# A change to a kernel

A Trainium2 kernel in raw Bass. Each change is traced through the code before it is run; then its result is given, and at the end why.

## The inputs

From the reference program:

~~~python
D_MODEL = 2048
BATCH = 1
SEQ = 256
DEPTH = 1
CHUNK = 64
Q_BLOCK = 128
D_MIX = D_MODEL
HGRN_WIDTH = D_MIX // 2
HGRN_DK = 128
HGRN_HEADS = HGRN_WIDTH // HGRN_DK
HGRN_DV = HGRN_WIDTH // HGRN_HEADS
FOX_WIDTH = D_MIX - HGRN_WIDTH
FOX_HEAD_DIM = 128
FOX_HEADS = FOX_WIDTH // FOX_HEAD_DIM
D_FF = ((8 * D_MODEL // 3 + 255) // 256) * 256
CONV_WIDTH = 3
EPS = 1e-6
FOX_GATE_BIAS_OFFSET = 2.0
IN_SIZES = (HGRN_HEADS * HGRN_DK, HGRN_HEADS * HGRN_DK, HGRN_WIDTH, HGRN_WIDTH,
            FOX_WIDTH, FOX_WIDTH, FOX_WIDTH, FOX_HEADS)
D_IN = sum(IN_SIZES)
DEPTH_2 = 2
N_MEM = 256
N_A_LAYERS = DEPTH_2 // 2
N_B_LAYERS = DEPTH_2 - N_A_LAYERS
HEAD_DIM = 128
MIX_WIDTH = D_MODEL
MEM_HEADS = 4
MEM_WIDTH = MEM_HEADS * HEAD_DIM
BRANCH_WIDTH = MIX_WIDTH - MEM_WIDTH
POOL_WINDOWS = (2, 4, 8, 16)
N_POOL_GROUPS = len(POOL_WINDOWS)
POOL_GROUP = BRANCH_WIDTH // N_POOL_GROUPS
MOBA_HEADS = BRANCH_WIDTH // HEAD_DIM
MOBA_BLOCK = 256
MOBA_TOPK = 3
Q_CHUNK = 64
def setup_inputs(seed=0):
    out = dict(first_inputs(seed))
    for name, value in second_inputs(seed + 1).items():
        if name != "x":
            out[name + "_2"] = value
    return out
def setup_inputs(seed=0):
    import zlib
    import numpy as np
    out = dict(_drawn_inputs(seed))
    spreads = {}
    factors = {'norm1_gain': 2.711,
     'hgrn_norm_gain': 6.517,
     'fox_gate_bias': 3.856,
     'norm2_gain': 4.063,
     'ffn_conv_b': 6.037,
     'final_norm_gain': 2.738,
     'mem_2': 3.74,
     'w_mem_kv_2': 3.602,
     'pool_scale_2': 8.0}
    for name, (base, spread) in spreads.items():
        noise = np.random.default_rng([zlib.crc32(name.encode()), seed]).standard_normal(out[name].shape)
        drawn = base * np.exp(spread * noise) if base else spread * noise
        out[name] = __import__('jax').numpy.asarray(drawn.astype(out[name].dtype))
    for name, factor in factors.items():
        out[name] = (out[name] * factor).astype(out[name].dtype)
    return out
~~~

## The kernel

This version passes the check below. Parts that the changes do not touch are left out, as marked.

~~~python
import concourse.bass as bass
from concourse import mybir
from contextlib import ExitStack
F32 = mybir.dt.float32
F32R = mybir.dt.float32r
U32 = mybir.dt.uint32
ALU = mybir.AluOpType
ACT = mybir.ActivationFunctionType
AX = mybir.AxisListType
P = 128
TOK = 256
TT = TOK // P
D = 2048
KT = D // P
HG = 1024
# ... lines 16 to 19 left out
FB = DFF // P
HB = FB // 2
BR = 1536
BB = BR // P
MH = 4
# ... lines 25 to 32 left out
SLOT = 2048
ds = bass.ds
# ... lines 35 to 41 left out
def program(nc, A):
    ctx = ExitStack()
    with ctx:
        def sb(name, shape, dt=F32):
            return ctx.enter_context(nc.sbuf_tensor(name, shape, dt))
        def sem(name):
            return ctx.enter_context(nc.semaphore(name))
# ... lines 49 to 54 left out
        colv = sb("colv", [P, 321])
        convp = sb("convp", [P, FB, 4])
        convc = sb("convc", [P, 2, 4])
        epsr = sb("epsr", [P, 1])
# ... lines 59 to 70 left out
        fwraw = sb("fwraw", [P, KT, HH])
        base = (nc.sbuf_base + 31) // 32 * 32
        ctx.enter_context(nc.sbuf_tensor("fence", [P, 200 * 256], F32))
        K = 1024
# ... lines 75 to 104 stand in the diff
        ablk = flat.rearrange("p (b t) -> p b t", t=TOK)
        sflat = scr[:, :, :].rearrange("p s n -> p (s n)")
        sblk = sflat.rearrange("p (b t) -> p b t", t=TOK)
        rflat = arena[:, :, :]
        G = ctx.enter_context(nc.psum_tensor("G", [P, 4, 512], F32))
        SB = ctx.enter_context(nc.psum_tensor("SB", [P, 2, 512], F32))
        TB = ctx.enter_context(nc.psum_tensor("TB", [P, 512], F32))
        OB = ctx.enter_context(nc.psum_tensor("OB", [P, 512], F32))
        XP = [SB[:, 0, :], SB[:, 1, :], TB[:, :], OB[:, :]]
# ... lines 114 to 116 left out
        pair_free = [sem("pair_free0"), sem("pair_free1")]
# ... lines 118 to 123 left out
        lb_exp = sem("lb_exp")
        stored, reloaded, out_stored = sem("stored"), sem("reloaded"), sem("out_stored")
        n_mean, n_xc, n_sq, n_stat = sem("n_mean"), sem("n_xc"), sem("n_sq"), sem("n_stat")
        n_ln, n_rstd, n_y, n_b, n_hi, n_lo = (sem("n_ln"), sem("n_rstd"), sem("n_y"), sem("n_b"),
                                              sem("n_hi"), sem("n_lo"))
        fw_loaded, fb_loaded, fw_hi, fw_lo = sem("fw_loaded"), sem("fb_loaded"), sem("fw_hi"), sem("fw_lo")
        fg_done, fg_seq, fg_act, fw_zero = sem("fg_done"), sem("fg_seq"), sem("fg_act"), sem("fw_zero")
        f_hi, f_lo = sem("f_hi"), sem("f_lo")
        g_sig, g_seq, g_ln, g_act = sem("g_sig"), sem("g_seq"), sem("g_ln"), sem("g_act")
        r_a, r_kt, r_attn, r_kv, r_state, r_o, r_oev = (sem("r_a"), sem("r_kt"), sem("r_attn"),
# ... lines 134 to 141 stand in the diff
        silu_done, p_seq, p_hi, p_lo = sem("silu_done"), sem("p_seq"), sem("p_hi"), sem("p_lo")
        pm_h, pm_l = sem("pm_hi"), sem("pm_lo")
        o_t, o_sb = sem("o_t"), sem("o_sb")
        q_scaled = sem("q_scaled")
# ... lines 146 to 151 stand in the diff
            v = kview(w)
            def source(i, j):
                return v[:, (j % 2) * 8:(j % 2) * 8 + 8, ds(i * cols_of_body + (col + (j // 2) * 256), 256)]
# ... lines 155 to 177 left out
            return [(j % 2, [(k, b // PG * PG + k) for k in range(PG)], P, 0, True, True)]
        phases = {}
        at_ = [(0, 0)]
# ... lines 181 to 187 stand in the diff
        add("in_qf", 4, std(A["w_in"], 0), act_ops)
        add("in_i", 2, std(A["w_in"], 2 * HG), act_ops, form="B")
        add("in_gqk", 6, std(A["w_in"], 3 * HG), act_ops)
        add("in_v", 2, std(A["w_in"], 6 * HG), act_ops, form="B")
# ... lines 192 to 213 left out
        def sp_phase(eng, name):
            p = phases[name]
            def body(i):
                for j in range(p.tpb):
# ... lines 218 to 220 left out
                    dst = sized(raw, j % 4, p.size).rearrange("p (t n) -> p t n", t=src.shape[1])
                    eng.dma_start(dst, src).then_inc(raw_loaded[j % 4], 16)
            loop(eng, p.bodies, body, p.name == "pool")
        def loop(eng, n, body, unroll=False):
# ... lines 225 to 230 left out
        def splits(eng, act, p, i, first, count=None):
# ... lines 232 to 242 left out
        def cut_phase(eng, act, name, evict, between=None):
            p = phases[name]
            def body(i, nxt, ni):
                if between is not None:
                    splits(eng, act, p, i, 2, 1)
                    between(4 * i)
                    splits(eng, act, p, i, 3, 1)
                    between(4 * i + 1)
                    evict(i, 0)
                    splits(eng, act, nxt, ni, 0, 1)
                    between(4 * i + 2)
                    splits(eng, act, nxt, ni, 1, 1)
                    between(4 * i + 3)
                    evict(i, 1)
                    return
                splits(eng, act, p, i, p.tpc)
                evict(i, 0)
                if nxt is not None:
                    splits(eng, act, nxt, ni, 0)
                evict(i, 1)
            if p.bodies > 1:
                loop(eng, p.bodies - 1, lambda i: body(i, p, i + 1), p.name == "pool" or between is not None)
            body(p.bodies - 1, follow.get(name), 0)
        def no_evict(i, cb):
# ... lines 267 to 273 stand in the diff
                    eng.wait_ge(lo_ready, i * p.tpb + (p.tile0 + j + 1))
                    if norm is not None:
                        eng.wait_ge(n_lo, 4 * norm + 2 + 2 * (j % 2))
# ... lines 277 to 279 left out
                    if j % p.tpc == 0:
                        tile_wait(eng, pair_free[cb], i + p.chunk0 // 2)
                    if name.startswith("down") and j < 2:
                        half = int(name[-1])
                        eng.wait_ge(h_lo, HB // 2 * half + (6 if j == 0 else 11))
                    last = None
                    for b, ks, width, col, first, final in p.mats(i, j):
                        bank = 2 * cb + b
                        for q, (kt, k) in enumerate(ks):
# ... lines 289 to 303 stand in the diff
            loop(eng, p.bodies, body, p.name == "pool" or between is not None)
        def chunk_wait(eng, p, i, cb):
            eng.wait_ge(tile_used, i * p.tpb + (p.tile0 + (cb + 1) * p.tpc))
        def left_wait(eng, p, i, cb):
            eng.wait_ge(pair_free[cb], i + (p.chunk0 // 2 + 1))
        def copy_evict(eng, name, block0):
# ... lines 310 to 336 stand in the diff
                    if norm >= 3:
                        sum_quarter(eng, xres[:, ds(i * 4, 4), :], i, n_sumx)
                    else:
                        eng.wait_ge(n_sq, i + (4 * norm + 1))
                        sum_quarter(eng, SQUARES[norm][:, ds(i * 4, 4), :], i, n_sums)
            return evict
        def phase_over(eng, name):
            n = phases[name].end[1] // 2
            eng.wait_ge(pair_free[0], n)
            eng.wait_ge(pair_free[1], n)
        NORMS = {0: (0, None, normt), 1: (16, None, normt), 2: (32, None, xres), 3: (48, 80, xres), 4: (64, 96, xres)}
# ... lines 348 to 352 left out
        def quarter(t, q):
            return t[:, 4 * q:4 * q + 4, :]
        def pe_norm(eng, u):
            if u >= 3:
                for q in range(4):
                    eng.wait_ge(n_sumx, 4 * (u - 3) + q + 1)
                    last = eng.matmul(OB[:, 0:TOK], meanw[:, :], part[:, q, :], start=q == 0, stop=q == 3)
                last.then_inc(n_mean, 1)
            if u in (1, 2):
                for q in range(4):
                    eng.wait_ge(n_sums, 4 * (u - 1) + q + 1)
                    last = eng.matmul(TB[:, 0:TOK], meanw[:, :], part[:, q, :], start=q == 0, stop=q == 3)
                last.then_inc(n_stat, 1)
                return
            for k in range(KT):
                if k % 4 == 0:
                    eng.wait_ge(n_sq, 4 * u + k // 4 + 1)
                last = eng.matmul(TB[:, 0:TOK], meanw[:, :], normt[:, k, :], start=k == 0, stop=k == KT - 1)
# ... lines 371 to 376 left out
        def squares_evict(eng, name, u):
            p = phases[name]
            def evict(i, cb):
                if cb:
                    left_wait(eng, p, i, 0)
                    left_wait(eng, p, i, 1)
                    eng.activation(SQUARES[u][:, ds(i * 4, 4), :], xres[:, ds(i * 4, 4), :], ACT.Square).then_inc(n_sq, 1)
# ... lines 384 to 389 left out
        def act_norm_out(eng, u, split=True, quarters=(0, 4)):
            gain, bias, dst = NORMS[u]
# ... lines 392 to 398 left out
        def pool_norm_bias(eng, u):
            gain, bias, dst = NORMS[u]
# ... lines 401 to 405 left out
        def dve_norm(eng, u, split=True, quarters=(0, 5)):
# ... lines 407 to 438 left out
        def pe_heads(eng, H, first=0, end=None):
# ... lines 440 to 480 left out
        def act_heads(eng, H, first=0, end=None):
            for step in range(first, H.n + 2 if end is None else end):
                h = step
                if h < H.n:
# ... lines 485 to 488 left out
                    for qt in range(TT):
                        nk = P * (qt + 1) if H.causal else TOK
                        ins = eng.activation(H.p[h % 2][:, qt, 0:nk], SB[:, g % 2, qt * TOK:qt * TOK + nk], ACT.Exp,
                                             bias=nmax[:, g % 2, qt:qt + 1], accum_out=psumr[:, g % 2, qt:qt + 1])
# ... lines 493 to 508 left out
        def dve_heads(eng, H, first=0, end=None):
            def maxima(h):
                if h < H.n:
                    g = H.first + h
                    eng.wait_ge(s_sc, g + 1)
                    if g >= 2:
                        eng.wait_ge(s_exp, g - 1)
                    for qt in range(TT):
                        nk = P * (qt + 1) if H.causal else TOK
                        ins = eng.tensor_reduce(nmax[:, g % 2, qt:qt + 1], SB[:, g % 2, qt * TOK:qt * TOK + nk],
                                                AX.X, ALU.max, negate=True)
                    ins.then_inc(s_mx, 1)
            def probabilities(h):
                if 0 <= h < H.n:
                    g = H.first + h
                    eng.wait_ge(s_exp, g + 1)
                    eng.reciprocal(pinv[:, g % 2, :], psumr[:, g % 2, :]).then_inc(s_inv, 1)
                    eng.wait_ge(s_inv, g + 1)
                    for qt in range(TT):
                        nk = P * (qt + 1) if H.causal else TOK
                        pr = H.p[h % 2][:, qt, 0:nk]
                        ins = eng.tensor_scalar(pr, pr, pinv[:, g % 2, qt:qt + 1], None, ALU.mult)
                    ins.then_inc(s_p, 1)
            for step in range(first, H.n + 2 if end is None else end):
                probabilities(step - 1)
                maxima(step)
                h = step - 2
                if 0 <= h < H.n:
                    g = H.first + h
                    eng.wait_ge(s_o, g + 1)
                    if H.out0 is None:
                        eng.tensor_copy(H.q(h), OB[:, 0:256]).then_inc(s_tmp, 1)
                        continue
                    if h >= 1:
                        eng.wait_ge(s_lo, H.cut + h)
                    if H.gate is None:
                        ins = eng.tensor_copy(rstd[:, :], OB[:, 0:256])
                    else:
                        ins = eng.tensor_tensor(rstd[:, :], OB[:, 0:256], H.gate(h), ALU.mult)
                    ins.then_inc(s_tmp, 1)
                    eng.wait_ge(s_hi, H.cut + h + 1)
                    eng.tensor_tensor(al[:, H.out0 + h, :], rstd[:, :], ah[:, H.out0 + h, :].bitcast(F32),
                                      ALU.subtract).then_inc(s_lo, 1)
        def tok_v(t):
            return lambda h, kt: t[:, kt, h * P:(h + 1) * P]
        slot_tok = lambda s, n: rflat[:, s, :].rearrange("p (a n) -> p a n", a=2)
        fox = Heads(0, HH, lambda h: ablk[:, 32 + h, :], lambda h: ablk[:, 40 + h, :], tok_v(slot_tok(6, HG)),
                    True, None, ringscr[:, 0:SLOT], forget=True)
# ... lines 557 to 563 stand in the diff
                        False, BB, flat[:, SLOT:2 * SLOT], gate=lambda h: ablk[:, 52 + h, :], cut=0)
        vshared = flat[:, 12 * TOK:24 * TOK].rearrange("p (a n) -> p a n", a=2)
        moba = Heads(12, BB, lambda h: ablk[:, 24 + h, :], lambda h: ablk[:, h, :], tok_v(vshared),
                     True, None, flat[:, 48 * TOK:48 * TOK + SLOT])
# ... lines 568 to 572 left out
        T = [scr[:, s, :] for s in range(4)]
        V_TOK = slot_tok(2, HG)
# ... lines 575 to 579 left out
        QD, KE, GS, OUT = rflat[:, 0, :], rflat[:, 1, :], rflat[:, 3, :], rflat[:, 0, :]
# ... lines 581 to 602 left out
        def _(pool):
            count = [0]
            def link(ins):
                count[0] += 1
                ins.then_inc(pool_seq, 1)
                pool.wait_ge(pool_seq, count[0])
# ... lines 609 to 645 left out
        def _(pe):
# ... lines 647 to 689 left out
            def recur(step):
# ... lines 691 to 711 left out
                if 0 <= h < HH:
# ... lines 713 to 716 left out
                    for t in range(TT):
                        pe.matmul(G[:, 3, t * P:(t + 1) * P], V_TOK[:, t, h * P:(h + 1) * P],
                                  attn_sb[h % 2][:, t * P:(t + 1) * P], start=True, stop=False)
                        for n in range(max(1, 2 * t), 2 * t + 2):
                            c = slice(n * CHUNK, (n + 1) * CHUNK)
                            last = pe.matmul(G[:, 3, c], state[h % 2][:, n - 1, :], head(QD, h)[:, c],
# ... lines 723 to 761 left out
            for t in range(TT):
                for q in range(4):
# ... lines 764 to 768 left out
                    for k in range(4):
                        last = pe.transpose(G[:, n % 4, k * P:(k + 1) * P], xres[:, 4 * q + k, t * P:(t + 1) * P], ident[:, :])
                    last.then_inc(o_t, 1)
        @block.scalar
        def _(act):
            splits(act, True, order[0], 0, 0)
            for g in range(8):
                act.wait_ge(in_t, g + 1)
                act.activation(memh[:, 2 * g:2 * g + 2, :], blocks(XP[g % 4]), ACT.Copy).then_inc(mem_hi, 1)
            for g in range(8):
                act.wait_ge(in_t, g + 9)
                act.activation(xres[:, 2 * g:2 * g + 2, :], blocks(XP[g % 4]), ACT.Copy).then_inc(x_ready, 1)
# ... lines 781 to 820 stand in the diff
            act.wait_ge(fg_act, 1)
            act.activation(fe, fe, ACT.Ln, bias=one1[:, 0:1]).then_inc(fg_act, 1)
            act.wait_ge(g_seq, 1)
            act.activation(T[0], rflat[:, 1, :], ACT.Ln).then_inc(g_act, 1)
            act_heads(act, fox, 0, 1)
            act.wait_ge(g_seq, 10)
            act.activation(T[0], T[2], ACT.Exp).then_inc(g_act, 1)
            act_heads(act, fox, 1, 2)
            act.wait_ge(g_seq, 12)
            act.activation(T[0], T[2], ACT.Exp, scale=-1.0).then_inc(g_act, 1)
# ... lines 831 to 834 left out
            for step in range(HH + 2):
# ... lines 836 to 845 left out
                if 0 <= h < HH:
                    act.wait_ge(r_o, h + 1)
                    act.activation(head(OUT, h), G[:, 3, 0:256], ACT.Copy).then_inc(r_oev, 1)
                    act.wait_ge(r_oev, h + 1)
                    act.activation(head(KE, h), head(OUT, h), ACT.Square).then_inc(r_sq, 1)
            act.wait_ge(s_tmp, HH)
            act.activation(ah[:, HH:KT, :], ablk[:, 32:40, :], ACT.Copy).then_inc(f_hi, 1)
            for b in range(4):
                act.wait_ge(r_stat, b + 1)
                act.activation(T[0][:, b * 512:(b + 1) * 512], G[:, b, :], ACT.Ln, bias=epsr[:, 0:1],
                               scale=float(D // P)).then_inc(r_ln, 1)
            for b in range(4):
                act.wait_ge(r_ln, b + 1)
                quarter = T[0][:, b * 512:(b + 1) * 512]
                act.activation(quarter, quarter, ACT.Exp, scale=-0.5).then_inc(r_rstd, 1)
            for b in range(4):
                act.wait_ge(r_seq, 2 * (b + 1))
                act.activation(ah[:, 2 * b:2 * b + 2, :], ablk[:, 2 * b:2 * b + 2, :], ACT.Copy).then_inc(r_hi, 1)
            cut_phase(act, True, "out", squares_evict(act, "out", 1))
            act_norm_scale(act, 1)
            act_norm_out(act, 1)
            def ffn_evict(name):
                p = phases[name]
                b0 = int(name[-1]) * (HB // 2)
# ... lines 870 to 884 stand in the diff
                cut_phase(act, True, f"ffn{half}", ffn_evict(f"ffn{half}"))
# ... lines 886 to 906 stand in the diff
            act.wait_ge(a_val, 1)
            act.activation(ah[:, BB:KT, :], ablk[:, 24:28, :], ACT.Copy).then_inc(a_hi, 1)
            cut_phase(act, True, "out0", no_evict)
# ... lines 910 to 925 stand in the diff
                act_heads(act, heads_b, q, q + 1)
                if q < 4:
                    act.wait_ge(b_val, q + 1)
                    act.activation(ah[:, 3 * q:3 * q + 3, :], ablk[:, 24 + 3 * q:27 + 3 * q, :],
                                   ACT.Copy).then_inc(b_hi, 1)
# ... lines 931 to 934 left out
            for n in range(0, 8, 2):
# ... lines 936 to 938 left out
                act.activation(sflat[:, n * 512:(n + 1) * 512], G[:, n % 4, :], ACT.Copy).then_inc(o_sb, 1)
        @block.vector
        def _(dve):
            counts = {}
            def link(sm, ins):
                key = sm.name
# ... lines 945 to 950 stand in the diff
                dve.wait_ge(mem_hi, g + 1)
                dve.tensor_tensor(meml[:, 2 * g:2 * g + 2, :], blocks(XP[g % 4]),
                                  memh[:, 2 * g:2 * g + 2, :].bitcast(F32), ALU.subtract).then_inc(mem_lo, 1)
# ... lines 954 to 957 left out
            dve.tensor_copy(convp[:, :, 0:2], colv[:, 124:212].rearrange("p (j b) -> p b j", j=2))
            dve.tensor_copy(convp[:, :, 2:4], colv[:, 229:317].rearrange("p (j b) -> p b j", j=2))
            p0, p1 = colv[:, 212:220], colv[:, 220:228]
            link(lb_chain, dve.tensor_tensor(lbt[:, 2, :], p0, p1, ALU.max))
# ... lines 962 to 990 stand in the diff
            link(fg_seq, dve.tensor_scalar(fx, TB[:, 0:TOK], fbias[:, 0:1], None, ALU.add))
            link(fg_seq, dve.scalar_tensor_tensor(fcT, fx, -1.0, fx, ALU.mult, ALU.max))
            link(fg_seq, dve.memset(ones, 1.0))
# ... lines 994 to 997 left out
            dve.tensor_scalar(rflat[:, 4, :], rflat[:, 4, :], SCALE, None, ALU.mult).then_inc(fg_seq, 1)
# ... lines 999 to 1022 left out
            for step in range(HH + 2):
# ... lines 1024 to 1033 left out
                if 0 <= h < HH:
# ... lines 1035 to 1037 left out
                    st = state[h % 2]
                    dve.tensor_copy(st[:, 0, :], G[:, 2, 0:P]).then_inc(r_state, 1)
                    for n in (1, 2):
                        dve.wait_ge(r_state, 3 * h + n)
                        dve.scalar_tensor_tensor(st[:, n, :], st[:, n - 1, :], decay[:, h, n:n + 1],
                                                 G[:, 2, n * P:(n + 1) * P], ALU.mult, ALU.add).then_inc(r_state, 1)
            dve.wait_ge(f_hi, 1)
            dve.tensor_tensor(al[:, HH:KT, :], ablk[:, 32:40, :], ah[:, HH:KT, :].bitcast(F32), ALU.subtract).then_inc(f_lo, 1)
            for b in range(5):
                if b < 4:
                    c = slice(b * 512, (b + 1) * 512)
                    dve.wait_ge(r_rstd, b + 1)
                    link(r_seq, dve.scalar_tensor_tensor(OUT[:, c], OUT[:, c], colv[:, 228:229], T[0][:, c],
                                                         ALU.mult, ALU.mult))
                    link(r_seq, dve.tensor_tensor(OUT[:, c], OUT[:, c], GS[:, c], ALU.mult))
                if b:
                    k = slice(2 * b - 2, 2 * b)
                    dve.wait_ge(r_hi, b)
                    dve.tensor_tensor(al[:, k, :], ablk[:, k, :], ah[:, k, :].bitcast(F32), ALU.subtract)\
                        .then_inc(r_lo, 1)
            cut_phase(dve, False, "out", residual_evict(dve, "out", norm=1))
            dve_norm(dve, 1)
            def ffn_evict(name):
                p = phases[name]
                b0 = int(name[-1]) * (HB // 2)
                def evict(i, cb):
# ... lines 1064 to 1084 stand in the diff
                return evict
            for half in range(2):
# ... lines 1087 to 1093 stand in the diff
                if m % 3:
                    return
                g = m // 3
                w, src = WINDOWS[g], ablk[:, PG * g:PG * g + PG, :]
# ... lines 1098 to 1105 left out
                link(p_seq, dve.tensor_tensor(pm[:, :, 0:w - 1], pads[cur][:, :, PAD:PAD + w - 1],
                                              invcnt[:, 0:w - 1].unsqueeze(1).broadcast_to([P, PG, w - 1]), ALU.mult))
                dve.tensor_tensor(pm, pm, src, ALU.subtract).then_inc(p_hi, 1)
                dve.wait_ge(p_hi, 2 * g + 2)
# ... lines 1110 to 1117 stand in the diff
            pmix = blocks(sflat[:, 28 * TOK:30 * TOK])
            def pool_evict(i, cb):
                c = 2 * i + cb
# ... lines 1121 to 1131 stand in the diff
            cut_phase(dve, False, "pool", pool_evict,
                      between=lambda m: dve_heads(dve, heads_a, m, min(m + 1, MH + 2)))
            dve.wait_ge(s_tmp, 12)
            dve.tensor_tensor(ablk[:, 24:28, :], ablk[:, 24:28, :], ablk[:, 28:32, :], ALU.mult).then_inc(a_val, 1)
            dve.wait_ge(a_hi, 1)
# ... lines 1137 to 1149 stand in the diff
            dve.wait_ge(s_tmp, 24)
            for step in range(MH + 2):
                dve_heads(dve, heads_b, step, step + 1)
                if step < 4:
                    o = ablk[:, 24 + 3 * step:27 + 3 * step, :]
                    dve.tensor_tensor(o, o, ablk[:, 36 + 3 * step:39 + 3 * step, :], ALU.mult).then_inc(b_val, 1)
# ... lines 1156 to 1189 left out
~~~

## The check

Each version is built for the chip and then run in the instruction-level simulator with its race detector on. The run must end, and the outputs must be finite and agree with the reference within bounds. A version can fail by a data race, a semaphore race, a deadlock, NaN or inf, wrong values, a read of memory that it has not written, or a refusal by the build. The simulator fills memory that was never written with NaN and refuses most reads of bytes that still belong to an earlier tile. The race detector takes semaphore waits and drains, with what follows from them, as order. Queue order serves between TensorE's matmuls and transposes, except in the row-tile case below; on another engine it does not order a compute instruction's write after an earlier compute instruction's read, whatever the distance. It also counts as data races, when nothing orders them, two engines on one PSUM bank and 32-partition quadrant, reads included; two matmuls from different row tiles of one tiling mode into one bank and quadrant; and two Pool instructions in which different Q7 cores both read or both write the same 16 partitions, the cores being counted from each operand's start partition. A wait on an engine's compute instruction covers its earlier compute instructions. Most reads of SBUF or PSUM bytes last written under another tensor's name are refused, padding included.

## Change 1, to the kernel above

~~~diff
--- before.py
+++ after.py
@@ -75,30 +75,31 @@
         def at(name, kib, shape, dt=F32):
             return nc.alloc_sbuf_tensor_at(name, shape, dt, offset=base + int(kib * K))
         raw = at("raw", 0, [P, 4, SLOT])
-        hi = at("hi", 32, [P, 4, SLOT], F32R)
-        lo = at("lo", 64, [P, 4, SLOT], F32R)
+        hl_ring = at("hl_ring", 32, [P, 4, 2, SLOT], F32R)
+        hi, lo = hl_ring[:, :, 0, :], hl_ring[:, :, 1, :]
         xres = at("xres", 96, [P, KT, TOK])
-        ah = at("ah", 112, [P, KT, TOK], F32R)
-        al = at("al", 128, [P, KT, TOK], F32R)
+        ahl = at("ahl", 112, [P, KT, 2, TOK], F32R)
+        ah, al = ahl[:, :, 0, :], ahl[:, :, 1, :]
         scr = at("scr", 112, [P, 4, SLOT])
         arena = at("arena", 144, [P, 7, SLOT])
         memtok = at("memtok", 112, [P, TT, D])
         xtok = at("xtok", 128, [P, TT, D])
-        memh = at("memh", 144, [P, KT, TOK], F32R)
-        meml = at("meml", 160, [P, KT, TOK], F32R)
+        memhl = at("memhl", 144, [P, KT, 2, TOK], F32R)
+        memh, meml = memhl[:, :, 0, :], memhl[:, :, 1, :]
         normt = at("normt", 176, [P, KT, TOK])
         vrows = at("vrows", 184, [P, 3, P])
         stage = at("stage", 192, [P, SLOT])
         fwhi = at("fwhi", 176, [P, KT, P], F32R)
         fwlo = at("fwlo", 184, [P, KT, P], F32R)
-        ringscr = at("ringscr", 48, [P, 2 * SLOT])
-        hh = at("hh", 144, [P, HB, TOK], F32R)
-        hl = at("hl", 144 + HB, [P, HB, TOK], F32R)
+        ringscr = at("ringscr", 64, [P, 2 * SLOT])
+        hhl = at("hhl", 144, [P, HB, 2, TOK], F32R)
+        hh, hl = hhl[:, :, 0, :], hhl[:, :, 1, :]
+        gsum = at("gsum", 194, [P, 2, TOK])
         cbuf = at("cbuf", 188, [P, 2, TOK])
         sbuf_ = at("silub", 190, [P, 2, TOK])
         hv = at("hv", 192, [P, 2, TOK])
-        ph_ = at("pooledh", 176, [P, BB, TOK], F32R)
-        pl_ = at("pooledl", 188, [P, BB, TOK], F32R)
+        phl = at("pooledhl", 176, [P, BB, 2, TOK], F32R)
+        ph_, pl_ = phl[:, :, 0, :], phl[:, :, 1, :]
         def blocks(t, n=8):
             return t.rearrange("p (b t) -> p b t", t=TOK)
         flat = arena[:, :, :].rearrange("p s n -> p (s n)")
@@ -134,8 +135,8 @@
                                                        sem("r_kv"), sem("r_state"), sem("r_o"), sem("r_oev"))
         r_sq, r_stat, r_ln, r_rstd, r_seq, r_hi, r_lo = (sem("r_sq"), sem("r_stat"), sem("r_ln"), sem("r_rstd"),
                                                   sem("r_seq"), sem("r_hi"), sem("r_lo"))
-        conv_cur, conv_c, conv_1, conv_s, h_hi, h_lo = (
-            sem("conv_cur"), sem("conv_c"), sem("conv_1"), sem("conv_s"), sem("h_hi"), sem("h_lo"))
+        conv_cur, conv_c, conv_1, conv_2, conv_s, h_hi, h_lo = (
+            sem("conv_cur"), sem("conv_c"), sem("conv_1"), sem("conv_2"), sem("conv_s"), sem("h_hi"), sem("h_lo"))
         s_sc, s_mx, s_exp, s_inv, s_p, s_t, s_tc, s_o, s_tmp, s_hi, s_lo = (
             sem("s_scores"), sem("s_max"), sem("s_exp"), sem("s_inv"), sem("s_probs"), sem("s_probsT"),
             sem("s_probsT_sb"), sem("s_out"), sem("s_out_sb"), sem("s_out_hi"), sem("s_out_lo"))
@@ -146,6 +147,8 @@
         a_val, a_hi, a_lo = sem("a_value"), sem("a_hi"), sem("a_lo")
         n_sumx, n_sums = sem("n_sumx"), sem("n_sums")
         b_val, b_hi, b_lo = sem("b_value"), sem("b_hi"), sem("b_lo")
+        half_added, gate_sum, up_sum, up_mul, pool_sum = (sem("half_added"), sem("gate_sum"), sem("up_sum"),
+                                                          sem("up_mul"), sem("pool_sum"))
         def kview(w):
             return w.rearrange("(t p) n -> p t n", p=P)
         def std(w, col, cols_of_body=512):
@@ -181,7 +184,7 @@
         def add(name, bodies, source, rhs, form="A", tpc=2, size=SLOT, mats=std_mats):
             p = phases[name] = Phase(name, bodies, tpc, size, source, mats, form, rhs, at_[0])
             at_[0] = p.end
-        mem_ops, act_ops, h_ops, pool_ops = (memh, meml), (ah, al), (hh, hl), (ph_, pl_)
+        mem_ops, act_ops, h_ops, pool_ops = memhl, ahl, hhl, phl
         for l in range(2):
             add(f"mem_k{l}", 1, std(A["w_mem_kv"][l], 0), mem_ops)
             add(f"mem_v{l}", 1, std(A["w_mem_kv"][l], 512), mem_ops, form="B")
@@ -267,7 +270,7 @@
             pass
         def pe_phase(eng, name, between=None, norm=None, halves=None):
             p = phases[name]
-            xh, xl = p.rhs
+            xhl = p.rhs
             def body(i):
                 for j in range(p.tpb):
                     s, cb = j % 4, j // p.tpc
@@ -289,15 +292,13 @@
                             st, sp = first and q == 0, final and q == len(ks) - 1
                             if p.form == "A":
                                 w = slice(kt * width + col, kt * width + col + P)
-                                wh, wl = hi[:, s, w], lo[:, s, w]
-                                pairs = [(wh, xh[:, k, :]), (wh, xl[:, k, :]), (wl, xh[:, k, :])]
+                                eng.matmul(G[:, bank, :], hi[:, s, w], xhl[:, k, :, :], start=st, stop=False)
+                                last = eng.matmul(G[:, bank, 0:TOK], lo[:, s, w], xhl[:, k, 0, :], start=False, stop=sp)
                             else:
                                 w = slice(kt * width, (kt + 1) * width)
-                                wh, wl = hi[:, s, w], lo[:, s, w]
                                 t = slice(b * P, (b + 1) * P)
-                                pairs = [(xh[:, k, t], wh), (xh[:, k, t], wl), (xl[:, k, t], wh)]
-                            for r, (l_, r_) in enumerate(pairs):
-                                last = eng.matmul(G[:, bank, 0:256], l_, r_, start=st and r == 0, stop=sp and r == 2)
+                                eng.matmul(G[:, bank, :], xhl[:, k, 0, t], hl_ring[:, s, :, w], start=st, stop=False)
+                                last = eng.matmul(G[:, bank, 0:TOK], xhl[:, k, 1, t], hi[:, s, w], start=False, stop=sp)
                     last.then_inc(tile_used, 1)
                     if between is not None:
                         between(4 * i + j)
@@ -310,27 +311,32 @@
             p = phases[name]
             def evict(i, cb):
                 chunk_wait(eng, p, i, cb)
-                eng.activation(ablk[:, ds(i * 4 + (block0 + 2 * cb), 2), :], G[:, 2 * cb:2 * cb + 2, 0:256],
-                               ACT.Copy).then_inc(pair_free[cb], 1)
+                eng.tensor_tensor(ablk[:, ds(i * 4 + (block0 + 2 * cb), 2), :], G[:, 2 * cb:2 * cb + 2, 0:TOK],
+                                  G[:, 2 * cb:2 * cb + 2, TOK:2 * TOK], ALU.add).then_inc(pair_free[cb], 1)
             return evict
         def token_evict(eng, name, dst):
             p = phases[name]
             def evict(i, cb):
                 chunk_wait(eng, p, i, cb)
-                eng.activation(dst[:, :, ds(i * 512 + cb * 256, 256)], G[:, 2 * cb:2 * cb + 2, 0:256],
-                               ACT.Copy).then_inc(pair_free[cb], 1)
+                eng.tensor_tensor(dst[:, :, ds(i * 512 + cb * 256, 256)], G[:, 2 * cb:2 * cb + 2, 0:TOK],
+                                  G[:, 2 * cb:2 * cb + 2, TOK:2 * TOK], ALU.add).then_inc(pair_free[cb], 1)
             return evict
+        RESIDUALS = ("out", "down0", "down1", "out0", "out1")
+        def res_base(name):
+            return 8 * RESIDUALS.index(name)
         def residual_evict(eng, name, alpha=None, norm=None):
             p = phases[name]
             def evict(i, cb):
                 chunk_wait(eng, p, i, cb)
                 x = xres[:, ds(i * 4 + 2 * cb, 2), :]
-                g = G[:, 2 * cb:2 * cb + 2, 0:256]
+                g0, g1 = G[:, 2 * cb:2 * cb + 2, 0:TOK], G[:, 2 * cb:2 * cb + 2, TOK:2 * TOK]
                 if alpha is None:
-                    ins = eng.tensor_tensor(x, x, g, ALU.add)
+                    ins = eng.tensor_tensor(x, x, g0, ALU.add)
                 else:
-                    ins = eng.scalar_tensor_tensor(x, x, alpha, g, ALU.mult, ALU.add)
-                ins.then_inc(pair_free[cb], 1)
+                    ins = eng.scalar_tensor_tensor(x, x, alpha, g0, ALU.mult, ALU.add)
+                ins.then_inc(half_added, 1)
+                eng.wait_ge(half_added, res_base(name) + 2 * i + cb + 1)
+                eng.tensor_tensor(x, x, g1, ALU.add).then_inc(pair_free[cb], 1)
                 if cb and norm is not None:
                     left_wait(eng, p, i, 0)
                     left_wait(eng, p, i, 1)
@@ -557,7 +563,7 @@
         memA = flat[:, 0:SLOT]
         heads_a = Heads(8, MH, lambda h: ablk[:, 24 + h, :], lambda h: memA[:, h * TOK:(h + 1) * TOK],
                         tok_v(memA[:, 1024:2048].rearrange("p (a n) -> p a n", a=2)),
-                        False, None, (sflat[:, 12 * TOK:16 * TOK], flat[:, 8 * TOK:12 * TOK]))
+                        False, None, (sflat[:, 24 * TOK:28 * TOK], flat[:, 8 * TOK:12 * TOK]))
         memB = flat[:, 0:SLOT]
         heads_b = Heads(24, MH, lambda h: ablk[:, 48 + h, :], lambda h: memB[:, h * TOK:(h + 1) * TOK],
                         tok_v(memB[:, 1024:2048].rearrange("p (a n) -> p a n", a=2)),
@@ -781,40 +787,27 @@
             act.wait_ge(x_ready, 8)
             act.wait_ge(vec_t, 1)
             act_norm_squares(act, 0)
-            def kv_evict(name, token):
-                p = phases[name]
-                def evict(i, cb):
-                    chunk_wait(act, p, i, cb)
-                    if name in ("mem_k1",):
-                        act.wait_ge(stored, 16)
-                    if token:
-                        dst = stage[:, 1024:2048].rearrange("p (a n) -> p a n", a=2)[:, :, cb * 256:(cb + 1) * 256]
-                    else:
-                        dst = blocks(stage[:, cb * 512:(cb + 1) * 512])
-                    act.activation(dst, G[:, 2 * cb:2 * cb + 2, 0:256], ACT.Copy).then_inc(pair_free[cb], 1)
-                return evict
-            cut_phase(act, True, "mem_k0", kv_evict("mem_k0", False))
+            cut_phase(act, True, "mem_k0", no_evict)
             act_norm_scale(act, 0)
             act_norm_out(act, 0, quarters=(0, 1))
             act.wait_ge(lb_chain, 3)
             act.activation(lbt[:, 2:4, :], lbt[:, 0:2, :], ACT.Exp).then_inc(lb_exp, 1)
-            cut_phase(act, True, "mem_v0", kv_evict("mem_v0", True))
+            cut_phase(act, True, "mem_v0", no_evict)
             act_norm_out(act, 0, quarters=(1, 2))
-            cut_phase(act, True, "mem_k1", kv_evict("mem_k1", False))
+            cut_phase(act, True, "mem_k1", no_evict)
             act_norm_out(act, 0, quarters=(2, 4))
-            cut_phase(act, True, "mem_v1", kv_evict("mem_v1", True))
+            cut_phase(act, True, "mem_v1", no_evict)
             act.wait_ge(fw_loaded, 16)
             act.wait_ge(fw_zero, 2)
             act.activation(fwhi[:, :, 0:HH], fwraw[:, :, :], ACT.Copy).then_inc(fw_hi, 1)
-            cut_phase(act, True, "in_qf", copy_evict(act, "in_qf", 0))
+            cut_phase(act, True, "in_qf", no_evict)
             phase_over(act, "in_qf")
             act.activation(rflat[:, 1, :], rflat[:, 1, :], ACT.Sigmoid).then_inc(g_sig, 1)
-            cut_phase(act, True, "in_i", token_evict(act, "in_i", V_TOK))
-            cut_phase(act, True, "in_gqk", copy_evict(act, "in_gqk", 24))
+            cut_phase(act, True, "in_i", no_evict)
+            cut_phase(act, True, "in_gqk", no_evict)
             phase_over(act, "in_gqk")
             act.activation(GS, GS, ACT.Silu).then_inc(g_act, 1)
-            act.wait_ge(stored, 32)
-            cut_phase(act, True, "in_v", token_evict(act, "in_v", slot_tok(6, HG)))
+            cut_phase(act, True, "in_v", no_evict)
             phase_over(act, "in_v")
             act.wait_ge(fg_seq, 2)
             act.activation(fe, fcT, ACT.Exp, scale=-1.0).then_inc(fg_act, 1)
@@ -870,15 +863,14 @@
                 def evict(i, cb):
                     n = i + b0
                     if cb == 0:
-                        chunk_wait(act, p, i, 0)
-                        act.wait_ge(conv_cur, n + 1)
+                        act.wait_ge(gate_sum, n + 1)
                         for b in range(2):
-                            act.activation(cbuf[:, b, :], G[:, b, 0:256], ACT.Identity, scale=convc[:, b, 2:3],
+                            act.activation(cbuf[:, b, :], gsum[:, b, :], ACT.Identity, scale=convc[:, b, 2:3],
                                            bias=convc[:, b, 3:4]).then_inc(conv_c, 1)
                     else:
-                        left_wait(act, p, i, 0)
+                        act.wait_ge(conv_2, n + 1)
                         act.activation(sbuf_[:, :, :], cbuf[:, :, :], ACT.Silu).then_inc(conv_s, 1)
-                        left_wait(act, p, i, 1)
+                        act.wait_ge(up_mul, n + 1)
                         act.activation(hh[:, ds(i * 2, 2), :], hv[:, :, :], ACT.Copy).then_inc(h_hi, 1)
                 return evict
             for half in range(2):
@@ -886,21 +878,21 @@
                 cut_phase(act, True, f"down{half}", squares_evict(act, "down1", 2) if half else no_evict)
             act_norm_scale(act, 2)
             act_norm_out(act, 2)
-            cut_phase(act, True, "in0_branch", copy_evict(act, "in0_branch", 0))
+            cut_phase(act, True, "in0_branch", no_evict)
             def pool_hi(m):
                 if m % 3 == 0:
                     g = m // 3
                     act.wait_ge(p_hi, 2 * g + 1)
                     act.activation(ph_[:, PG * g:PG * g + PG, :], pool_out(g), ACT.Copy).then_inc(p_hi, 1)
-            cut_phase(act, True, "in0_gate", copy_evict(act, "in0_gate", 12), between=pool_hi)
+            cut_phase(act, True, "in0_gate", no_evict, between=pool_hi)
             act.wait_ge(p_lo, 4)
-            cut_phase(act, True, "in0", copy_evict(act, "in0", 24))
+            cut_phase(act, True, "in0", no_evict)
             phase_over(act, "in0")
             act.activation(ablk[:, 12:24, :], ablk[:, 12:24, :], ACT.Silu).then_inc(silu_done, 1)
             act.activation(ablk[:, 28:32, :], ablk[:, 28:32, :], ACT.Silu).then_inc(silu_done, 1)
             def pool_evict(i, cb):
                 c = 2 * i + cb
-                left_wait(act, phases["pool"], i, cb)
+                act.wait_ge(pool_sum, c + 1)
                 act.activation(ah[:, 2 * c:2 * c + 2, :], blocks(sflat[:, 28 * TOK:30 * TOK]), ACT.Copy).then_inc(pm_h, 1)
             cut_phase(act, True, "pool", pool_evict,
                       between=lambda m: act_heads(act, heads_a, m, min(m + 1, MH + 2)))
@@ -910,16 +902,15 @@
             act_norm_squares(act, 3)
             act_norm_scale(act, 3)
             act_norm_out(act, 3)
-            cut_phase(act, True, "kvs_k", copy_evict(act, "kvs_k", 0))
-            cut_phase(act, True, "kvs_v", token_evict(act, "kvs_v", vshared))
-            cut_phase(act, True, "in1_q", copy_evict(act, "in1_q", 24))
-            cut_phase(act, True, "in1_gate", copy_evict(act, "in1_gate", 36),
+            cut_phase(act, True, "kvs_k", no_evict)
+            cut_phase(act, True, "kvs_v", no_evict)
+            cut_phase(act, True, "in1_q", no_evict)
+            cut_phase(act, True, "in1_gate", no_evict,
                       between=lambda m: act_heads(act, moba, m, m + 1))
             act_heads(act, moba, BB)
             phase_over(act, "in1_gate")
             act.activation(ablk[:, 36:48, :], ablk[:, 36:48, :], ACT.Silu).then_inc(silu_done, 1)
-            act.wait_ge(s_o, 24)
-            cut_phase(act, True, "in1", copy_evict(act, "in1", 48))
+            cut_phase(act, True, "in1", no_evict)
             phase_over(act, "in1")
             act.activation(ablk[:, 52:56, :], ablk[:, 52:56, :], ACT.Silu).then_inc(silu_done, 1)
             for q in range(MH + 2):
@@ -945,6 +936,19 @@
                 counts[key] = counts.get(key, 0) + 1
                 ins.then_inc(sm, 1)
                 dve.wait_ge(sm, counts[key])
+            def kv_evict(name, token):
+                p = phases[name]
+                def evict(i, cb):
+                    chunk_wait(dve, p, i, cb)
+                    if name in ("mem_k1",):
+                        dve.wait_ge(stored, 16)
+                    if token:
+                        dst = stage[:, 1024:2048].rearrange("p (a n) -> p a n", a=2)[:, :, cb * 256:(cb + 1) * 256]
+                    else:
+                        dst = blocks(stage[:, cb * 512:(cb + 1) * 512])
+                    dve.tensor_tensor(dst, G[:, 2 * cb:2 * cb + 2, 0:TOK], G[:, 2 * cb:2 * cb + 2, TOK:2 * TOK],
+                                      ALU.add).then_inc(pair_free[cb], 1)
+                return evict
             dve.wait_ge(consts, 1)
             splits(dve, False, order[0], 0, 0)
             for g in range(8):
@@ -962,29 +966,30 @@
             dve.tensor_tensor(lbt[:, 0, :], p0, lbt[:, 2, :], ALU.subtract).then_inc(lb_chain, 1)
             dve.tensor_tensor(lbt[:, 1, :], p1, lbt[:, 2, :], ALU.subtract).then_inc(lb_chain, 1)
             counts[lb_chain.name] = 3
-            cut_phase(dve, False, "mem_k0", no_evict)
+            cut_phase(dve, False, "mem_k0", kv_evict("mem_k0", False))
             dve_norm(dve, 0, quarters=(0, 1))
             dve.wait_ge(lb_exp, 1)
             link(lb_chain, dve.tensor_tensor(lbt[:, 0, :], lbt[:, 2, :], lbt[:, 3, :], ALU.add))
             link(lb_chain, dve.reciprocal(lbt[:, 1, :], lbt[:, 0, :]))
             link(lb_chain, dve.tensor_tensor(lb[:, :], lbt[:, 2, :], lbt[:, 1, :], ALU.mult))
             link(lb_chain, dve.tensor_scalar(omlb[:, :], lb[:, :], -1.0, 1.0, ALU.mult, ALU.add))
-            cut_phase(dve, False, "mem_v0", no_evict)
+            cut_phase(dve, False, "mem_v0", kv_evict("mem_v0", True))
             dve_norm(dve, 0, quarters=(1, 2))
-            cut_phase(dve, False, "mem_k1", no_evict)
+            cut_phase(dve, False, "mem_k1", kv_evict("mem_k1", False))
             dve_norm(dve, 0, quarters=(2, 5))
-            cut_phase(dve, False, "mem_v1", no_evict)
+            cut_phase(dve, False, "mem_v1", kv_evict("mem_v1", True))
             dve.wait_ge(fw_hi, 1)
             dve.tensor_tensor(fwlo[:, :, 0:HH], fwraw[:, :, :], fwhi[:, :, 0:HH].bitcast(F32), ALU.subtract).then_inc(fw_lo, 1)
-            cut_phase(dve, False, "in_qf", no_evict)
-            cut_phase(dve, False, "in_i", no_evict)
+            cut_phase(dve, False, "in_qf", copy_evict(dve, "in_qf", 0))
+            cut_phase(dve, False, "in_i", token_evict(dve, "in_i", V_TOK))
             dve.wait_ge(g_sig, 1)
             for h in range(HH):
                 f = head(rflat[:, 1, :], h)
                 ins = dve.tensor_scalar(f, f, omlb[:, h:h + 1], lb[:, h:h + 1], ALU.mult, ALU.add)
             link(g_seq, ins)
-            for n in ("in_gqk", "in_v"):
-                cut_phase(dve, False, n, no_evict)
+            cut_phase(dve, False, "in_gqk", copy_evict(dve, "in_gqk", 24))
+            dve.wait_ge(stored, 32)
+            cut_phase(dve, False, "in_v", token_evict(dve, "in_v", slot_tok(6, HG)))
             phase_over(dve, "in_v")
             dve.wait_ge(fg_done, 1)
             dve.wait_ge(fb_loaded, 16)
@@ -1064,21 +1069,29 @@
                     n = i + b0
                     if cb == 0:
                         dve.tensor_copy(convc[:, :, :], convp[:, ds(i * 2 + 2 * b0, 2), :]).then_inc(conv_cur, 1)
+                        chunk_wait(dve, p, i, 0)
+                        dve.tensor_tensor(gsum[:, :, :], G[:, 0:2, 0:TOK], G[:, 0:2, TOK:2 * TOK], ALU.add)\
+                            .then_inc(pair_free[0], 1)
+                        left_wait(dve, p, i, 0)
                         dve.wait_ge(conv_cur, n + 1)
+                        dve.sem_inc(gate_sum, 1)
                         for b in range(2):
                             dve.wait_ge(conv_c, n * 2 + (b + 1))
-                            dve.scalar_tensor_tensor(cbuf[:, b, 1:TOK], G[:, b, 0:TOK - 1], convc[:, b, 1:2],
+                            dve.scalar_tensor_tensor(cbuf[:, b, 1:TOK], gsum[:, b, 0:TOK - 1], convc[:, b, 1:2],
                                                      cbuf[:, b, 1:TOK], ALU.mult, ALU.add).then_inc(conv_1, 1)
                         for b in range(2):
                             dve.wait_ge(conv_1, n * 2 + (b + 1))
-                            ins = dve.scalar_tensor_tensor(cbuf[:, b, 2:TOK], G[:, b, 0:TOK - 2], convc[:, b, 0:1],
+                            ins = dve.scalar_tensor_tensor(cbuf[:, b, 2:TOK], gsum[:, b, 0:TOK - 2], convc[:, b, 0:1],
                                                            cbuf[:, b, 2:TOK], ALU.mult, ALU.add)
-                        ins.then_inc(pair_free[0], 1)
+                        ins.then_inc(conv_2, 1)
                     else:
                         chunk_wait(dve, p, i, 1)
+                        dve.tensor_tensor(hv[:, :, :], G[:, 2:4, 0:TOK], G[:, 2:4, TOK:2 * TOK], ALU.add)\
+                            .then_inc(pair_free[1], 1)
+                        left_wait(dve, p, i, 1)
                         dve.wait_ge(conv_s, n + 1)
-                        ins = dve.tensor_tensor(hv[:, :, :], sbuf_[:, :, :], G[:, 2:4, 0:256], ALU.mult)
-                        ins.then_inc(pair_free[1], 1)
+                        dve.tensor_tensor(hv[:, :, :], sbuf_[:, :, :], hv[:, :, :], ALU.mult).then_inc(up_mul, 1)
+                        dve.wait_ge(up_mul, n + 1)
                         dve.wait_ge(h_hi, n + 1)
                         dve.tensor_tensor(hl[:, ds(i * 2, 2), :], hv[:, :, :], hh[:, ds(i * 2, 2), :].bitcast(F32),
                                           ALU.subtract).then_inc(h_lo, 1)
@@ -1087,7 +1100,7 @@
                 cut_phase(dve, False, f"ffn{half}", ffn_evict(f"ffn{half}"))
                 cut_phase(dve, False, f"down{half}", residual_evict(dve, f"down{half}", norm=2 if half else None))
             dve_norm(dve, 2)
-            cut_phase(dve, False, "in0_branch", no_evict)
+            cut_phase(dve, False, "in0_branch", copy_evict(dve, "in0_branch", 0))
             phase_over(dve, "in0_branch")
             link(p_seq, dve.memset(flat[:, 24 * TOK:24 * TOK + 2 * PG * W], 0.0))
             def pool_group(m):
@@ -1110,8 +1123,8 @@
                 dve.tensor_tensor(pl_[:, PG * g:PG * g + PG, :], pm, ph_[:, PG * g:PG * g + PG, :].bitcast(F32),
                                   ALU.subtract).then_inc(p_lo, 1)
                 dve.wait_ge(p_lo, g + 1)
-            cut_phase(dve, False, "in0_gate", no_evict, between=pool_group)
-            cut_phase(dve, False, "in0", no_evict)
+            cut_phase(dve, False, "in0_gate", copy_evict(dve, "in0_gate", 12), between=pool_group)
+            cut_phase(dve, False, "in0", copy_evict(dve, "in0", 24))
             phase_over(dve, "in0")
             dve.tensor_scalar(ablk[:, 24:28, :], ablk[:, 24:28, :], SCALE, None, ALU.mult).then_inc(q_scaled, 1)
             dve.wait_ge(silu_done, 2)
@@ -1121,11 +1134,15 @@
                 chunk_wait(dve, phases["pool"], i, cb)
                 if c:
                     dve.wait_ge(pm_l, c)
+                dve.tensor_tensor(pmix, G[:, 2 * cb:2 * cb + 2, 0:TOK], G[:, 2 * cb:2 * cb + 2, TOK:2 * TOK], ALU.add)\
+                    .then_inc(pair_free[cb], 1)
+                left_wait(dve, phases["pool"], i, cb)
                 for b in range(2):
                     j = 2 * c + b
-                    ins = dve.scalar_tensor_tensor(pmix[:, b, :], G[:, 2 * cb + b, 0:256], colv[:, 112 + j:113 + j],
+                    ins = dve.scalar_tensor_tensor(pmix[:, b, :], pmix[:, b, :], colv[:, 112 + j:113 + j],
                                                    ablk[:, 12 + j, :], ALU.mult, ALU.mult)
-                ins.then_inc(pair_free[cb], 1)
+                ins.then_inc(pool_sum, 1)
+                dve.wait_ge(pool_sum, c + 1)
                 dve.wait_ge(pm_h, c + 1)
                 dve.tensor_tensor(al[:, 2 * c:2 * c + 2, :], pmix, ah[:, 2 * c:2 * c + 2, :].bitcast(F32),
                                   ALU.subtract).then_inc(pm_l, 1)
@@ -1137,13 +1154,15 @@
             dve.tensor_tensor(al[:, BB:KT, :], ablk[:, 24:28, :], ah[:, BB:KT, :].bitcast(F32), ALU.subtract).then_inc(a_lo, 1)
             cut_phase(dve, False, "out0", residual_evict(dve, "out0", ALPHA, norm=3))
             dve_norm(dve, 3)
-            for n in ("kvs_k", "kvs_v", "in1_q"):
-                cut_phase(dve, False, n, no_evict)
+            cut_phase(dve, False, "kvs_k", copy_evict(dve, "kvs_k", 0))
+            cut_phase(dve, False, "kvs_v", token_evict(dve, "kvs_v", vshared))
+            cut_phase(dve, False, "in1_q", copy_evict(dve, "in1_q", 24))
             phase_over(dve, "in1_q")
             dve.tensor_scalar(ablk[:, 24:36, :], ablk[:, 24:36, :], SCALE, None, ALU.mult).then_inc(q_scaled, 1)
-            cut_phase(dve, False, "in1_gate", no_evict, between=lambda m: dve_heads(dve, moba, m, m + 1))
+            cut_phase(dve, False, "in1_gate", copy_evict(dve, "in1_gate", 36), between=lambda m: dve_heads(dve, moba, m, m + 1))
             dve_heads(dve, moba, BB)
-            cut_phase(dve, False, "in1", no_evict)
+            dve.wait_ge(s_o, 24)
+            cut_phase(dve, False, "in1", copy_evict(dve, "in1", 48))
             phase_over(dve, "in1")
             dve.tensor_scalar(ablk[:, 48:52, :], ablk[:, 48:52, :], SCALE, None, ALU.mult).then_inc(q_scaled, 1)
             dve.wait_ge(silu_done, 4)
~~~

### Trace

1. Diff inventory, in order.
 - Layout: `hl_ring` at 32 KiB (64 KiB long), `ahl` at 112 (32 KiB), `memhl` at 144, `ringscr` moved 48 to 64, `hhl` at 144, `gsum` at 194, `phl` at 176. `scr` stays at 112.
 - Semaphores: `conv_2`, `half_added`, `gate_sum`, `up_sum`, `up_mul`, `pool_sum`.
 - `pe_phase`: three 256-column matmuls become one of 512 columns and one of 256, in bank `2 * cb + b` of `G`.
 - Evictions: ACT copies become DVE adds of the two halves of a bank. The residual becomes two adds.
 - `heads_a` scratch moves to `sflat[:, 24 * TOK:28 * TOK]`.
 - Most ACT phases become `no_evict`; kv and the `stored` and `s_o` waits move to DVE; ffn and pool get new sums on DVE and new waits on ACT.

2. Matmul arithmetic. Form A writes `G[:, bank, :]`, 512 fp32 = 2 KiB, one bank. Columns 0:256 get wh·xh and 256:512 get wh·xl; the second matmul adds wl·xh to 0:256. With `start=st` on the first, the bits of the whole bank clear, and later k-tiles use `start=False`, so both halves accumulate. Form B gives xh·wh and xh·wl, then xl·wh on 0:256. The added halves equal the old three products. The upper half never gets `stop`, and the Trainium skill's PSUM page says `last_mm` has no observable effect on hardware. The arithmetic closes.

3. Ring. Slot s of `hl_ring` is 32+16s to 48+16s KiB. `ringscr` is 16 KiB at 64, exactly slot 2; formerly it covered hi slots 2 and 3. Before the heads, `cut_phase` splits only the next phase's first two tiles (slots 0 and 1, at 32 to 64). `ringscr` stays clear of them.

4. The FFN region. `hhl` has HB blocks of 2 KiB from 144, the same end as the old pair. `gsum` at 194 is 2 KiB and begins where `hv` (192 to 194) ends. DVE writes `gsum` before ACT reads it after `gate_sum`. For trip n=0: `conv_cur` reaches 1, the sum raises `pair_free[0]`, `left_wait` and the `conv_cur` wait follow, then `gate_sum` becomes 1 and ACT reads. Can trip 1 overwrite `gsum` while ACT reads? DVE waited for `conv_c` 2 in trip 0. For `cbuf`: ACT's trip 1 `Identity` comes after `h_hi` of trip 0, and its own `Silu` read finished before `conv_s`, which DVE awaited before `up_mul`. `hv`: the trip 1 write follows `h_hi` and the subtract; DVE has no visible wait on `h_lo` for trip 0's subtract. This place stays slightly uncertain: `hl` subtract reads `hv`, and the printed next write of `hv` comes after DVE waits on later DVE semaphores (`conv_cur`, `gate_sum` path). A wait on an engine's compute instruction covers its earlier compute instructions, so `conv_cur >= n+1` covers it.

5. Residual: `half_added` base is 8 per phase, with 4 bodies × 2 chunks = 8. `2 * i + cb + 1` runs 1 to 8, then 9 to 16. The wait covers the first add before the second reads x. Counts agree.

6. DVE operands. `eng.tensor_tensor(ablk..., G[..., 0:TOK], G[..., TOK:2 * TOK], ALU.add)` takes both tensor inputs from PSUM. The Trainium skill's PSUM page says a VectorE instruction may take at most one tensor input from PSUM, and that with two the second is read as zeros without an error. On the chip the xl (or wl) term is lost in each such evict. Whether the build or simulator acts on this rule is not stated. The concern stays open as a secondary fault: either a refusal or a lost low-order term.

7. `ahl` against `scr`. Both start at 112. Block k of `ah` is at 112+2k to 113+2k and `al` at 113+2k to 114+2k. Pool: blocks 0 to 11 end at 136, heads_a scratch is 136 to 140, `pmix` is 140 to 142. Those are disjoint, so the scratch move matches the new layout.

8. The HGRN tail, unchanged code over moved buffers. `T[0]` is `scr[:, 0, :]`, 112 to 120; quarter b is 112+2b to 114+2b. Formerly `ah[:, 2b:2b+2]` was the same 2 KiB as quarter b. Now `ah[:, 0:2, :]` covers 112 to 113 and 114 to 115, so block 1 lies in quarter 1.
 - ACT for b=0: `act.wait_ge(r_seq, 2)`, then `act.activation(ah[:, 0:2, :], ...)` writes 114 to 115.
 - DVE for b=0: two linked operations bring `r_seq` to 2. For b=1 it waits `r_rstd` 2 and reads `T[0][:, 512:1024]`, 114 to 116.
 
 Does anything order the read before the write? The read raises `r_seq` to 3; ACT waits only for 2. Does anything order the write before it? DVE waits `r_hi` 1 only after both b=1 operations. Nothing does.

9. Middle trip b=1: ACT waits `r_seq` 4 and writes `ah[:, 2:4, :]` at 116 to 117 and 118 to 119, quarters 2 and 3. DVE reads quarter 2 in its b=2 trip, after `r_seq` 4, with only `r_hi` 1 awaited. That is again unordered, and here DVE first does an `al` subtract, so the read may even find `ahl` bytes. Last trip b=3: `ah[:, 6:8, :]` is 124 to 127, outside `T[0]`.

10. `ah[:, HH:KT, :]` is now at 128 to 143, under `T[2]` and `T[3]`, whose last uses are partly in left-out lines; no finding there.

11. Weighing. The riskiest moved access is ACT's `ah` write over `T[0]` quarters still to be read by DVE; no semaphore separates them on any schedule, so a race report is expected. The two-PSUM-input adds could bring a refusal earlier or wrong values, but the stated rule names no refusal. Misnamed or overwritten `T[0]` bytes are a consequence of the same race. The forecast is a data race.

Verdict before the run: it fails with a data race (chance of passing: 4 in 100).

### Result

The version was refused by the build.

~~~text
AssertionError: tensor_tensor: in0 and in1 cannot both be in PSUM; an instruction reads at most one non-scalar input from PSUM (copy one to SBUF first)
  line 969, in _: cut_phase(dve, False, "mem_k0", kv_evict("mem_k0", False))
  line 268, in cut_phase: body(p.bodies - 1, follow.get(name), 0)
  line 262, in body: evict(i, 0)
  line 949, in evict: dve.tensor_tensor(dst, G[:, 2 * cb:2 * cb + 2, 0:TOK], G[:, 2 * cb:2 * cb + 2, TOK:2 * TOK],
~~~

## Trying a fix

Step 6 found this: `kv_evict`, reached from `mem_k0`, passes two `G` halves as in0 and in1. All six such sums need one PSUM input, so one reduction over both halves serves. Steps 8 and 9's race is also mended: reads of `T[0]` must precede writes of `ah`.

~~~diff
--- before.py
+++ after.py
@@ -306,4 +306,6 @@
         def chunk_wait(eng, p, i, cb):
             eng.wait_ge(tile_used, i * p.tpb + (p.tile0 + (cb + 1) * p.tpc))
+        def both(cb):
+            return G[:, 2 * cb:2 * cb + 2, :].rearrange("p b (h t) -> p b t h", t=TOK)
         def left_wait(eng, p, i, cb):
             eng.wait_ge(pair_free[cb], i + (p.chunk0 // 2 + 1))
@@ -312,6 +314,6 @@
             def evict(i, cb):
                 chunk_wait(eng, p, i, cb)
-                eng.tensor_tensor(ablk[:, ds(i * 4 + (block0 + 2 * cb), 2), :], G[:, 2 * cb:2 * cb + 2, 0:TOK],
-                                  G[:, 2 * cb:2 * cb + 2, TOK:2 * TOK], ALU.add).then_inc(pair_free[cb], 1)
+                eng.tensor_reduce(ablk[:, ds(i * 4 + (block0 + 2 * cb), 2), :], both(cb),
+                                  AX.X, ALU.add).then_inc(pair_free[cb], 1)
             return evict
         def token_evict(eng, name, dst):
@@ -319,6 +321,6 @@
             def evict(i, cb):
                 chunk_wait(eng, p, i, cb)
-                eng.tensor_tensor(dst[:, :, ds(i * 512 + cb * 256, 256)], G[:, 2 * cb:2 * cb + 2, 0:TOK],
-                                  G[:, 2 * cb:2 * cb + 2, TOK:2 * TOK], ALU.add).then_inc(pair_free[cb], 1)
+                eng.tensor_reduce(dst[:, :, ds(i * 512 + cb * 256, 256)], both(cb),
+                                  AX.X, ALU.add).then_inc(pair_free[cb], 1)
             return evict
         RESIDUALS = ("out", "down0", "down1", "out0", "out1")
@@ -853,5 +855,5 @@
                 act.activation(quarter, quarter, ACT.Exp, scale=-0.5).then_inc(r_rstd, 1)
             for b in range(4):
-                act.wait_ge(r_seq, 2 * (b + 1))
+                act.wait_ge(r_seq, 8)
                 act.activation(ah[:, 2 * b:2 * b + 2, :], ablk[:, 2 * b:2 * b + 2, :], ACT.Copy).then_inc(r_hi, 1)
             cut_phase(act, True, "out", squares_evict(act, "out", 1))
@@ -947,6 +949,5 @@
                     else:
                         dst = blocks(stage[:, cb * 512:(cb + 1) * 512])
-                    dve.tensor_tensor(dst, G[:, 2 * cb:2 * cb + 2, 0:TOK], G[:, 2 * cb:2 * cb + 2, TOK:2 * TOK],
-                                      ALU.add).then_inc(pair_free[cb], 1)
+                    dve.tensor_reduce(dst, both(cb), AX.X, ALU.add).then_inc(pair_free[cb], 1)
                 return evict
             dve.wait_ge(consts, 1)
@@ -1056,5 +1057,5 @@
                                                          ALU.mult, ALU.mult))
                     link(r_seq, dve.tensor_tensor(OUT[:, c], OUT[:, c], GS[:, c], ALU.mult))
-                if b:
+            for b in range(1, 5):
                     k = slice(2 * b - 2, 2 * b)
                     dve.wait_ge(r_hi, b)
@@ -1071,5 +1072,5 @@
                         dve.tensor_copy(convc[:, :, :], convp[:, ds(i * 2 + 2 * b0, 2), :]).then_inc(conv_cur, 1)
                         chunk_wait(dve, p, i, 0)
-                        dve.tensor_tensor(gsum[:, :, :], G[:, 0:2, 0:TOK], G[:, 0:2, TOK:2 * TOK], ALU.add)\
+                        dve.tensor_reduce(gsum[:, :, :], both(0), AX.X, ALU.add)\
                             .then_inc(pair_free[0], 1)
                         left_wait(dve, p, i, 0)
@@ -1087,5 +1088,5 @@
                     else:
                         chunk_wait(dve, p, i, 1)
-                        dve.tensor_tensor(hv[:, :, :], G[:, 2:4, 0:TOK], G[:, 2:4, TOK:2 * TOK], ALU.add)\
+                        dve.tensor_reduce(hv[:, :, :], both(1), AX.X, ALU.add)\
                             .then_inc(pair_free[1], 1)
                         left_wait(dve, p, i, 1)
@@ -1135,5 +1136,5 @@
                 if c:
                     dve.wait_ge(pm_l, c)
-                dve.tensor_tensor(pmix, G[:, 2 * cb:2 * cb + 2, 0:TOK], G[:, 2 * cb:2 * cb + 2, TOK:2 * TOK], ALU.add)\
+                dve.tensor_reduce(pmix, both(cb), AX.X, ALU.add)\
                     .then_inc(pair_free[cb], 1)
                 left_wait(dve, phases["pool"], i, cb)
~~~

Each reduction reads one PSUM tensor, adds the halves at stride `TOK`, and keeps its single increment, so no count moves. ACT writes `ah` only after `r_seq` 8; DVE reaches 8 before it first waits for `r_hi`, so no deadlock follows. New risks are the shape rules for a four-dimensional reduction input and `sem_inc`, whose line was not yet built. Uses of moved buffers in left-out lines could also hide a race. A pass is somewhat likelier than not. Chance of passing: 58 in 100.

The patched version passed the check.

The pass confirms that the six reductions build and compute right values; the patched version was not run on a chip. The patch cures the fault and keeps the wide matmuls. The `r_seq` and loop edits were not tested alone. The waits for 8 add more order than needed: with the split DVE loop kept, waits of 3, 7, 6 and 8 for b = 0 to 3 would serve, so the overlap of the ACT copies with the DVE multiplications is given up. The split of the loop is needed for the wait of 7. In the old loop DVE waits for `r_hi` 2 before it can raise `r_seq` to 7, so a wait of 7 on ACT would deadlock.

## Why change 1 failed

The deciding rule is the builder's own assertion, and the Trainium skill's PSUM page states the same limit for VectorE. Before the change each of these evictions read one half of a bank, as a single PSUM input, so the rule had nothing to object to.

The second fault, mended in the same patch, was not shown by a run. Its rule is that a read on one engine and a later write of the same bytes on another need a wait between them. Formerly quarter b of `T[0]` and `ah[:, 2 * b:2 * b + 2, :]` were the same 2 KiB, so the wait on `r_seq` protected it. For quarter 3 the order exists but is the wrong one: in its b=2 trip DVE waits for `r_hi` 2, which follows the ACT write of `ah` block 3 at 118 to 119 KiB, and then itself writes `al` block 3 at 119 to 120. It reads quarter 3 only in the b=3 trip, after the ACT write; its own `al` write is ahead of that read in program order only.

On a chip. The build refuses this version, so no program exists and nothing reaches a chip.

The trace in hindsight. Step 6 found the deciding operands and cited the limit, then left it as "a secondary fault: either a refusal or a lost low-order term". Step 11 ranked it below the race because "the stated rule names no refusal". An operand rule broken by a static operand can be checked while the program is built, before any race detector runs. `G` is declared with `nc.psum_tensor`, so both inputs were plainly in PSUM, and `mem_k0` is the first DVE eviction. That pointed to a refusal by the build first.

Steps 8 and 9 describe a second fault: `ah` blocks now lie over later quarters of `T[0]`. Step 11 says that no semaphore separates these accesses on any schedule and that overwritten bytes are a consequence of the race. That is false for quarter 3: the wait for `r_hi` 2 puts the ACT write before the read, so those bytes are overwritten on every schedule.

Step 9 says the read of quarter 2 may find `ahl` bytes because of the `al` subtract. The subtract for b=1 writes blocks 0 and 1, at 113 to 114 and 115 to 116 KiB, not quarter 2. The danger to quarter 2 is the ACT write of `ah[:, 2:4, :]`.

To carry over. When an eviction that copied one PSUM view becomes a VectorE add of two halves of a bank, check where both tensor inputs live. Where the builder checks such a rule, the refusal comes before any race in the same version can be reported, so weigh it first.
